# A change to a kernel

A Trainium2 kernel in raw Bass. Each change is traced through the code before it is run; then its result is given, and at the end why.

## The inputs

From the reference program:

~~~python
D_MODEL = 1024
BATCH = 1
SEQ = 256
DEPTH = 2
CHUNK = 64
N_MIXERS = 3
ALPHA = (2.0 * DEPTH) ** 0.25
BETA = (8.0 * DEPTH) ** -0.25
LN_EPS = 1e-5
RMS_EPS = 1e-6
SC_WIDTH = 3
MLA_HEADS = 8
QK_NOPE = 128
QK_ROPE = 64
V_HEAD = 128
Q_LORA = 3 * D_MODEL // 8
KV_LORA = D_MODEL // 4
ROPE_THETA = 10000.0
Q_BLOCK = 128
CONF_WIDTH = 31
D_FF = 4 * D_MODEL
N_A = len(range(0, DEPTH, N_MIXERS))
N_B = len(range(1, DEPTH, N_MIXERS))
N_C = len(range(2, DEPTH, N_MIXERS))
DEPTH_2 = 1
LEFT_CHUNKS = 8
BAND = LEFT_CHUNKS + 1
EPS = 1e-5
D_FF_2 = 2816
SSD_HEADS = 16
SSD_HEAD_DIM = 64
SSD_INNER = SSD_HEADS * SSD_HEAD_DIM
SSD_GROUPS = 2
SSD_STATE = 128
CONV_WIDTH = 4
CONV_DIM = SSD_INNER + 2 * SSD_GROUPS * SSD_STATE
ATT_HEADS = 8
ATT_HEAD_DIM = 64
ATT_INNER = ATT_HEADS * ATT_HEAD_DIM
MAX_REL = 256
MIX_WIDTH = SSD_INNER + ATT_INNER
PROJ_DIM = SSD_INNER + CONV_DIM + SSD_HEADS + 3 * ATT_INNER
_drawn_inputs = setup_inputs
def setup_inputs(seed=0):
    out = dict(first_inputs(seed))
    for name, value in second_inputs(seed + 1).items():
        if name != "x":
            out[name + "_2"] = value
    return out
def setup_inputs(seed=0):
    import zlib
    import numpy as np
    out = dict(_drawn_inputs(seed))
    spreads = {}
    factors = {'mla_g_q': 8.0,
     'mla_g_kv': 8.0,
     'ffn1_norm_2': 5.394,
     'mix_norm_2': 2.936,
     'conv_b_2': 15.315,
     'ssd_norm_2': 27.529,
     'rel_bias_2': 26.563,
     'ffn2_norm_2': 23.028,
     'final_norm_2': 22.773,
     'd_skip_2': 46.108}
    for name, (base, spread) in spreads.items():
        noise = np.random.default_rng([zlib.crc32(name.encode()), seed]).standard_normal(out[name].shape)
        drawn = base * np.exp(spread * noise) if base else spread * noise
        out[name] = __import__('jax').numpy.asarray(drawn.astype(out[name].dtype))
    for name, factor in factors.items():
        out[name] = (out[name] * factor).astype(out[name].dtype)
    return out
~~~

## The kernel

This version passes the check below. Parts that the changes do not touch are left out, as marked.

~~~python
from contextlib import ExitStack
import numpy as np
import concourse.bass as bass
from concourse import mybir
F32 = mybir.dt.float32
F32R = mybir.dt.float32r
BF16 = mybir.dt.bfloat16
ACT = mybir.ActivationFunctionType
ALU = mybir.AluOpType
AX_X = mybir.AxisListType.X
P = 128
TOKENS = 256
TILES = TOKENS // P
D = 1024
KD = D // P
HALF = 512
CHUNK_F = 256
CT = CHUNK_F // P
RING = 4
SLAB = 2048
ATTN_CHUNK = 64
# ... lines 22 to 28 left out
HEADS = 8
NOPE, ROPE, Q_LORA, KV_LORA = 128, 64, 384, 256
KQ, KKV = Q_LORA // P, KV_LORA // P
QK_SCALE = float(NOPE + ROPE) ** -0.5
SSD_HEADS, SSD_HD, SSD_GROUPS = 16, 64, 2
SSD_INNER = SSD_HEADS * SSD_HD
XBC = SSD_INNER + 2 * SSD_GROUPS * P
ATT_HD = 64
ATT_INNER = HEADS * ATT_HD
REL = 513
MIX = SSD_INNER + ATT_INNER
Z0, XBC0, DT0 = 0, SSD_INNER, SSD_INNER + XBC
Q0 = DT0 + SSD_HEADS
K0, V0 = Q0 + ATT_INNER, Q0 + 2 * ATT_INNER
MASKED = -1.0e30
SC_TAPS, XBC_TAPS = 3, 4
XT = XBC // P
ROW_SC, ROW_XBC, ROW_XBC_B = 0, SC_TAPS * KD, SC_TAPS * KD + XBC_TAPS * XT
ROWS = ROW_XBC_B + XT
C_ID, C_ALPHA, C_ANTI, C_TRI, C_AFTER, C_SWAP, C_COS, C_SIN = 0, 128, 256, 384, 512, 640, 768, 1024
# ... lines 49 to 66 left out
def two_blocks(nc, t, consts, out):
# ... lines 68 to 73 left out
    N_SG = 4 * SG_CHUNKS
# ... lines 75 to 78 left out
    S_MLA = S_FF[0] + N_FF
    S_SG = [S_FF[1] + N_FF, S_FF[1] + N_FF + N_SG + N_HY]
    S_HY = S_SG[0] + N_SG
    N_SLABS = S_SG[1] + N_SG
    width = [SLAB] * N_SLABS
    loads = [1] * N_SLABS
# ... lines 85 to 88 left out
    DQ, KV, UQ, UK, UV, WO = S_MLA, S_MLA + 2, S_MLA + 4, S_MLA + 8, S_MLA + 9, S_MLA + 10
    UQ_COLS = 2 * (NOPE + ROPE)
    KV_COLS = KV_LORA + 2 * ROPE
    for m in (DQ, DQ + 1):
        width[m] = 4 * Q_LORA
    for m in (KV, KV + 1):
# ... lines 95 to 102 stand in the diff
        landed_at.append(16 * used_dmas[m % RING])
    with ExitStack() as ctx:
        def sb(name, shape, dt=F32):
# ... lines 106 to 109 left out
        weight_hi = sb("weight_hi", [P, RING, SLAB], F32R)
        weight_lo = sb("weight_lo", [P, RING, SLAB], F32R)
        x_tok = sb("x_tok", [P, TILES, D])
        normed = sb("normed", [P, TILES, D])
        xh = sb("xh", [P, KD, TOKENS], F32R)
        xl = sb("xl", [P, KD, TOKENS], F32R)
        hh = sb("hh", [P, 2 * CT, TOKENS], F32R)
        hl = sb("hl", [P, 2 * CT, TOKENS], F32R)
        tmp_a = sb("tmp_a", [P, HALF])
        tmp_b = sb("tmp_b", [P, HALF])
# ... lines 120 to 125 left out
        rows = sb("rows", [ROWS, P])
        cols = sb("cols", [P, ROWS])
        zeros = sb("zeros", [P, HALF], BF16)
        mask_row = sb("mask_row", [1, P], BF16)
        mask_ones = sb("mask_ones", [1, ATTN_CHUNK], BF16)
# ... lines 131 to 133 left out
        rstd = sb("rstd", [P, 4])
        sumsq = sb("sumsq", [P, 4])
# ... lines 136 to 138 left out
        acc = ctx.enter_context(nc.psum_tensor("acc", [P, 4, HALF], F32))
        up = [ctx.enter_context(nc.psum_tensor(f"up{i}", [P, HALF], F32)) for i in range(4)]
        ident = cst[:, C_ID:C_ID + P]
        alpha_ident = cst[:, C_ALPHA:C_ALPHA + P]
        anti = cst[:, C_ANTI:C_ANTI + P]
        tri = cst[:, C_TRI:C_TRI + P]
        after = cst[:, C_AFTER:C_AFTER + P]
# ... lines 146 to 148 left out
        at = [0]
# ... lines 150 to 162 left out
        prob_a = take(2 * 384, 2, 384)
        v_a = normed
        latent_q = normed[:, 0, 0:2 * Q_LORA].rearrange("p (t n) -> p t n", t=TILES)
        latent_kv = normed[:, 1, 0:2 * KV_LORA].rearrange("p (t n) -> p t n", t=TILES)
        at[0] = 0
        bc_t = take(4 * TOKENS, 4, TOKENS)
        xs_t = take(8 * TOKENS, 8, TOKENS)
        hankel = xs_t
        q_b = take(4 * TOKENS, 4, TOKENS)
        k_b = take(4 * TOKENS, 4, TOKENS)
        v_b = take(TILES * HALF, TILES, HALF)
        xdt = take(TILES * D, TILES, D)
# ... lines 175 to 177 left out
        prob_b = arena[:, 0:2 * 384].rearrange("p (a b) -> p a b", a=2)
        dt_work = take(10 * 32, 10, 32)
        a_row = take(SSD_HEADS)
        dtb_row = take(SSD_HEADS)
        dskip_row = take(SSD_HEADS)
        y_tok = normed
        z_gate = (bias, xdt_end)
        def adt_tile(tile):
            return dt_work[:, 8, tile * SSD_HEADS:(tile + 1) * SSD_HEADS]
        def cum_head(tile, h):
            return dt_work[:, 4, tile * SSD_HEADS + h:tile * SSD_HEADS + h + 1]
        head_max = sb("head_max", [P, 2, HEADS, 2])
# ... lines 190 to 194 left out
        hi_done, lo_done, slab_used = sem("hi_done"), sem("lo_done"), sem("slab_used")
# ... lines 196 to 198 left out
        class Sems:
            def __init__(self, part, names):
                self.s = {n: sem(f"{part}_{n}") for n in names.split()}
            def __getitem__(self, n):
                return self.s[n]
        NORMS = 8
        norm = [Sems(f"norm{b}", "rows rstd tok" + " stat" * (b <= 4) + " resid squares" * (b >= 4)) if b else None for b in range(NORMS)]
        turned, operand_high, operand_low, acc_part = (
            sem("turned"), sem("operand_high"), sem("operand_low"), sem("acc_part"))
        sc = Sems("sc", "c_copied ch_made conv0 y_made y_hi chunk")
        mlp = [Sems(f"mlp{i}", "relu squared hidden_hi chunk") for i in range(2)]
# ... lines 210 to 218 stand in the diff
            return w.rearrange("(k p) (c f) -> p k c f", p=P, f=CHUNK_F)
        def down_chunks(w):
            return w.rearrange("(c j p) n -> p c j n", p=P, j=CT)
        def spread(v, n):
            return v.rearrange("(a n) -> a n", a=1).to_broadcast([P, n])
        def raw3(m, a, b):
            return raw[:, m % RING, 0:a * b].rearrange("p (a b) -> p a b", a=a)
        def heads(a, n=8):
            return a.rearrange("p (h d) -> p h d", h=n)
        def per_head(a, n=8):
            return a.unsqueeze(2).to_broadcast([P, n, SSD_HD])
        def mla_out(g):
            return (slice(0, P), g), up[3][:, 0:TOKENS]
# ... lines 232 to 237 stand in the diff
            def load(m, dst, src):
                sp.dma_start(dst, src).then_inc(landed[m % RING], 16)
            def place_free(m):
                if m >= RING:
                    sp.wait_ge(lo_done, m - RING + 1)
# ... lines 243 to 336 left out
            for j in range(4):
                place_free(WO + j)
                load(WO + j, raw3(WO + j, CT, D), w[:, j, :, :])
# ... lines 340 to 350 stand in the diff
                    load(s + j, raw3(s + j, KD, CHUNK_F), w[:, :, f0 + j * CHUNK_F:f0 + (j + 1) * CHUNK_F])
            w = down_chunks(t["w_out_2"][0])
            for j in range(6):
# ... lines 354 to 362 left out
        def _(pool):
            steps = [0]
            def then(ins):
                steps[0] += 1
                ins.then_inc(pool_step, 1)
                pool.wait_ge(pool_step, steps[0])
# ... lines 369 to 391 left out
                    root(rstd[:, tile:tile + 1], mean_var[:, tile, 1:2], LN_EPS).then_inc(norm[b]["rstd"], 1)
# ... lines 393 to 418 left out
            pool.dma_start(gain2[:, :], spread(t["ssd_norm_2"][0], D)).then_inc(hy["rows"], 16)
            rms_root(5)
            pool.dma_start(a_row, spread(t["a_log_2"][0], SSD_HEADS)).then_inc(hy["rows"], 16)
            pool.dma_start(dtb_row, spread(t["dt_bias_2"][0], SSD_HEADS)).then_inc(hy["rows"], 16)
            pool.dma_start(dskip_row, spread(t["d_skip_2"][0], SSD_HEADS)).then_inc(hy["rows"], 16)
# ... lines 424 to 429 stand in the diff
                pool.wait_ge(hy["xs_out"], g + 1)
                nc.gpsimd.tensor_tensor(y, y, per_head(dskip_row[:, 8 * h:8 * h + 8]), ALU.mult).then_inc(hy["y_skip"], 1)
            rel = t["rel_bias_2"][0]
# ... lines 433 to 438 stand in the diff
            rms_root(6)
            pool.wait_ge(norm[6]["tok"], 2 * TILES)
            norm_rows(7, (gain[:, :], t["final_norm_2"], D))
            rms_root(7)
        @block.scalar
        def _(act):
            steps = [0]
            def then(ins):
                steps[0] += 1
                ins.then_inc(act_step, 1)
                act.wait_ge(act_step, steps[0])
            def copy(dst, src, **kw):
                return nc.scalar.activation(dst, src, ACT.Copy, **kw)
            def round_slab(m):
                if m >= N_SLABS:
                    return
                act.wait_ge(landed[m % RING], landed_at[m])
                if m >= RING:
                    act.wait_ge(slab_used, m - RING + 1)
                copy(weight_hi[:, m % RING, 0:width[m]], raw[:, m % RING, 0:width[m]]).then_inc(hi_done, 1)
# ... lines 459 to 462 left out
            def operand_hi(b, last=None, between=False):
                def followers():
                    round_slab(last - 1 + RING)
                    round_slab(last + RING)
                for g in range(4):
                    tile, h = g // 2, g % 2
                    act.wait_ge(turned, 4 * b + g + 1)
                    copy(xh[:, 4 * h:4 * h + 4, tile * P:(tile + 1) * P],
                         up[g][:, :].rearrange("p (k n) -> p k n", k=4)).then_inc(operand_high, 1)
                    if between and g == 1:
                        followers()
                if last is not None and not between:
                    followers()
# ... lines 476 to 585 left out
                                     accum_out=sumsq[:, tile:tile + 1]).then_inc(mla["sumsq"], 1)
            round_slab(DQ + RING)
            round_slab(DQ + 1 + RING)
            for tile in range(TILES):
                act.wait_ge(mla["latent_ps"], 1 + tile)
                nc.scalar.activation((tmp_c, tmp_d)[tile][:, 0:KV_LORA], acc[:, 2 * tile + 1, 0:KV_LORA], ACT.Square,
                                     scale=float(KV_LORA) ** -0.5, accum_out=sumsq[:, 2 + tile:3 + tile])\
# ... lines 593 to 613 left out
            for j in range(4):
                if j < 3:
                    act.wait_ge(mla["k_ps"], j + 1)
                else:
                    act.wait_ge(slab_used, UK + 1)
                copy(k_nope[:, 2 * j:2 * j + 2, :], up[j][:, :].rearrange("p (h n) -> p h n", h=2))\
                    .then_inc(mla["k_out"], 1)
            round_slab(UQ + 2 + RING)
# ... lines 622 to 635 stand in the diff
                        nc.scalar.activation(prob[:, h % 2, P:384], S[:, P:384], ACT.Exp, scale=scale,
                                             bias=head_max[:, 1, h, 1:2], accum_out=head_sum[:, 0, h, 1:2])\
                            .then_inc(q["probs"], 1)
                    if 1 <= h <= HEADS:
                        g = h - 1
                        act.wait_ge(q["turned"], g + 1)
                        if g >= 2:
                            act.wait_ge(q["o_ps"], g - 1)
                        copy(prob_t[:, g % 2, :], t_bank[:, 0:384]).then_inc(q["t_out"], 1)
                    if h >= lag:
                        g = h - lag
                        act.wait_ge(q["o_ps"], g + 1)
# ... lines 648 to 654 stand in the diff
                    round_slab((UK, UV)[h - 6] + RING)
            round_slab(WO + RING)
            round_slab(WO + 1 + RING)
            operand_hi(3, WO + 3)
            mlp_part(1)
            mean_squares(4)
# ... lines 661 to 677 stand in the diff
                nc.scalar.activation(dst, (tmp_a, tmp_b)[j % 2][:, :].rearrange("p (f n) -> p f n", f=CT), ACT.Silu)\
                    .then_inc(hy["xbc"], 1)
            for j in range(6):
                act.wait_ge(slab_used, HX + j + 1)
# ... lines 682 to 684 left out
                for f in range(CT):
                    ft = CT * j + f
                    nc.scalar.activation(
                        cy[:, f * TOKENS:(f + 1) * TOKENS], up[j % 4][:, f * TOKENS:(f + 1) * TOKENS], ACT.Identity,
                        scale=cols[:, ROW_XBC + (XBC_TAPS - 1) * XT + ft:][:, 0:1],
# ... lines 690 to 694 left out
            def keys_queries(j):
                act.wait_ge(slab_used, HQK + j + 1)
                dst = (q_b, k_b)[j // 2][:, CT * (j % 2):CT * (j % 2) + CT, :]
                copy(dst, up[2 + j % 2][:, :].rearrange("p (f n) -> p f n", f=CT),
                     scale=(float(ATT_HD) ** -0.5 if j < 2 else 1.0)).then_inc(hy["qk_out"], 1)
# ... lines 700 to 704 left out
            for g in range(4):
                act.wait_ge(hy["xs_ps"], g + 1)
                copy(y_tok[:, g // 2, g % 2 * HALF:(g % 2 + 1) * HALF], acc[:, g, :]).then_inc(hy["xs_out"], 1)
            keys_queries(1)
            for g in range(SSD_GROUPS):
                act.wait_ge(hy["cb_ps"], g + 1)
# ... lines 711 to 717 stand in the diff
                    act.wait_ge(hy["seg"], 4 * (n + 1))
                    if n >= 2:
                        act.wait_ge(hy["y_ps"], n - 1)
                    nc.scalar.activation((tmp_c, tmp_d)[n % 2][:, :], (tmp_a, tmp_b)[n % 2][:, :], ACT.Exp)\
                        .then_inc(hy["exp"], 1)
# ... lines 723 to 736 left out
                act.wait_ge(hy["y_gated"], 1 + tile)
                nc.scalar.activation(z_gate[tile][:, :], y_tok[:, tile, :], ACT.Square, scale=float(D) ** -0.5,
                                     accum_out=sumsq[:, 2 + tile:3 + tile]).then_inc(hy["sumsq"], 1)
# ... lines 740 to 751 left out
        def _(dve):
            steps = [0]
            vec = nc.vector
            def then(ins):
                steps[0] += 1
                ins.then_inc(dve_step, 1)
                dve.wait_ge(dve_step, steps[0])
            def rest(dst, whole, high):
                return vec.tensor_tensor(dst, whole, high.bitcast(F32), ALU.subtract)
            def split_slab(m):
                if m >= N_SLABS:
                    return
                dve.wait_ge(hi_done, m + 1)
                w = width[m]
                rest(weight_lo[:, m % RING, 0:w], raw[:, m % RING, 0:w], weight_hi[:, m % RING, 0:w])\
                    .then_inc(lo_done, 1)
# ... lines 768 to 774 left out
            def operand_lo(b, tiles=range(TILES)):
                for tile in tiles:
                    for h in range(2):
                        g = 2 * tile + h
                        dve.wait_ge(operand_high, 4 * b + g + 1)
                        rest(xl[:, 4 * h:4 * h + 4, tile * P:(tile + 1) * P],
                             up[g][:, :].rearrange("p (k n) -> p k n", k=4),
                             xh[:, 4 * h:4 * h + 4, tile * P:(tile + 1) * P]).then_inc(operand_low, 1)
# ... lines 783 to 790 left out
            def layer_norm(b, last, rows_landed, ready, middle=None):
                for tile in range(TILES):
# ... lines 793 to 803 left out
                    for h, c in enumerate(HALVES):
                        ins = vec.scalar_tensor_tensor(x[:, c], acc[:, 2 * tile + h, :], mean_var[:, tile, 0:1], gain[:, c],
                                                       ALU.subtract, ALU.mult)
                    then(ins)
                    dve.wait_ge(norm[b]["rstd"], tile + 1)
# ... lines 809 to 820 left out
                    dve.wait_ge(norm[b]["rstd"], roots_before + tile + 1)
# ... lines 822 to 833 left out
            for c in range(SC_CHUNKS):
# ... lines 835 to 842 left out
                for back in (1, 2):
                    for f in range(CT):
                        o = f * TOKENS
                        row = ROW_SC + (SC_TAPS - 1 - back) * KD + CT * c + f
                        ins = vec.scalar_tensor_tensor(
# ... lines 848 to 936 left out
                dve.wait_ge(mla["rstd"], 2 + tile)
# ... lines 938 to 954 left out
            for j in range(4):
                if j < 2:
                    split_slab(UQ + j + RING)
                rotate(j + 1, q_rot[:, j, :])
            split_slab(UQ + 2 + RING)
# ... lines 960 to 966 stand in the diff
                        g = h - 1
                        dve.wait_ge(q["probs"], 2 * g + 2)
                        then(vec.reciprocal(head_sum[:, 1, g, :], head_sum[:, 0, g, :]))
                        for a, b, n in ((0, P, 0), (P, 384, 1)):
                            vec.tensor_scalar(prob[:, g % 2, a:b], prob[:, g % 2, a:b], head_sum[:, 1, g, n:n + 1], None,
# ... lines 972 to 980 stand in the diff
                        between()
                    for g in range(max(h - lag - (late and h == HEADS), 0), h - lag + (not late or h != HEADS - 1)):
                        dve.wait_ge(q["o_hi"], g + 1)
# ... lines 984 to 990 stand in the diff
                if h in (7, 8):
                    split_slab((UK, UV)[h - 7] + RING)
            split_slab(WO + RING)
# ... lines 994 to 1003 left out
            add_product(5, S_HY - 1, 0.5, range(3))
            rms_norm(5, gain[:, :], 0, 16, [0])
# ... lines 1006 to 1026 stand in the diff
            then(vec.tensor_tensor(z_dt, z_dt, e_dt, ALU.mult))
            then(vec.tensor_tensor(z2_dt, z_dt, z_dt, ALU.mult))
            then(vec.tensor_scalar(series, z2_dt, 1.0 / 19, None, ALU.mult))
# ... lines 1030 to 1034 left out
            for tile in range(TILES):
                sl = slice(tile * SSD_HEADS, (tile + 1) * SSD_HEADS)
                ins = vec.tensor_tensor(minus_adt[:, sl], dt[:, sl], exp_a[:, 0:SSD_HEADS], ALU.mult)
            then(ins)
            vec.tensor_scalar(adt, minus_adt, -1.0, None, ALU.mult).then_inc(hy["adt"], 1)
            for j in range(6):
                cy, ps = (tmp_a, tmp_b)[j % 2], up[j % 4]
                dve.wait_ge(hy["tap0"], CT * (j + 1))
                for back in (1, 2, 3):
                    for f in range(CT):
                        o = f * TOKENS
                        row = ROW_XBC + (XBC_TAPS - 1 - back) * XT + CT * j + f
                        ins = vec.scalar_tensor_tensor(
# ... lines 1048 to 1051 left out
                ins.then_inc(hy["conv"], 1)
                split_slab(HX + j + RING)
                if j == 4:
                    dve.wait_ge(hy["cum_ps"], 1)
# ... lines 1056 to 1061 stand in the diff
                tile, h = g // 2, g % 2
                dve.wait_ge(hy["xs_out"], g + 1)
                hd = tile * SSD_HEADS + 8 * h
                vec.tensor_tensor(heads(xdt[:, tile, h * HALF:(h + 1) * HALF]), heads(acc[:, g, :]),
                                  per_head(dt[:, hd:hd + 8]), ALU.mult).then_inc(hy["xdt"], 1)
# ... lines 1067 to 1079 left out
            for g in range(SSD_GROUPS):
                dve.wait_ge(hy["off_ps"], g + 1)
                part = (tmp_a, tmp_b)[g][:, :]
                vec.tensor_tensor(heads(part), heads(up[g][:, :]),
                                  per_head(dt_work[:, 7, SSD_HEADS + 8 * g:SSD_HEADS + 8 * g + 8]), ALU.mult)\
                    .then_inc(hy["off_taken"], 1)
            dve.wait_ge(hy["off_taken"], SSD_GROUPS)
            for g in range(SSD_GROUPS):
                y = y_tok[:, 1, g * HALF:(g + 1) * HALF]
                vec.tensor_tensor(y, y, (tmp_a, tmp_b)[g][:, :], ALU.add).then_inc(hy["y_sum"], 1)
# ... lines 1090 to 1096 stand in the diff
                y = y_tok[:, tile, g * HALF:(g + 1) * HALF]
                dve.wait_ge(hy["y_ps"], 2 * p + 2)
                vec.tensor_tensor(y, acc[:, 0, :], y, ALU.add).then_inc(hy["y_sum"], 1)
            for p in range(4):
# ... lines 1101 to 1113 stand in the diff
                    cb = cb_diag[:, 2 * g + tile:2 * g + tile + 1, :].to_broadcast([P, 4, P])
                    vec.tensor_tensor(w, w, cb, ALU.mult).then_inc(hy["seg_w"], 1)
                heads_b(2 * p + 1, lambda: split_slab(HZ + p - 1 + RING) if p in (1, 2) else None)
# ... lines 1117 to 1121 left out
                dve.wait_ge(hy["y_sum"], 4 + 2 * tile)
                dve.wait_ge(hy["z_gate"], 4 * TILES)
                vec.tensor_tensor(y, y, z_gate[tile][:, :], ALU.mult).then_inc(hy["y_gated"], 1)
# ... lines 1125 to 1128 left out
                dve.wait_ge(hy["rstd"], tile + 1)
# ... lines 1130 to 1137 left out
                     xh[:, 4 * f:4 * f + 4, tile * P:(tile + 1) * P]).then_inc(hy["y_lo"], 1)
# ... lines 1139 to 1148 left out
        def _(pe):
            mm = nc.tensor.matmul
            def weights(m, off=0):
                pe.wait_ge(lo_done, off + (m + 1))
# ... lines 1153 to 1220 left out
            def turn_tile(b, src, tile):
                if b == 0:
                    pe.wait_ge(x_landed[tile], 16)
                for h in range(2):
                    if b:
                        pe.wait_ge(norm[b]["tok"], 2 * tile + h + 1)
                    for j in range(4):
                        f = (4 * h + j) * P
                        ins = nc.tensor.transpose(up[2 * tile + h][:, j * P:(j + 1) * P], src[:, tile, f:f + P], ident)
                    ins.then_inc(turned, 1)
# ... lines 1231 to 1323 left out
            def token_product(m, dst, n, step, k_tiles, x_tile, first, last, tiles=range(TILES)):
                for tile in tiles:
                    for k in range(k_tiles):
                        c = k * step
                        cut = slice(tile * P, (tile + 1) * P)
                        ins = token_block([dst(tile)], xh[:, x_tile + k, cut], xl[:, x_tile + k, cut],
# ... lines 1330 to 1358 stand in the diff
                    ins = key_latent(j, tile)
                ins.then_inc(mla["latent_ps"], 1)
            for j in range(2):
                up_block(up[0][:, 0:TOKENS], KV + j, KV_LORA, KV_COLS, 4, 4 * j, 0, j == 0, j == 1)\
                    .then_inc(slab_used, 1)
# ... lines 1364 to 1368 left out
            for g in range(3):
                pe.wait_ge(mla["latent"], TILES if g < 2 else 2 * TILES)
                blocks = (((0, 0), (0, 1), (1, 0), (1, 1)), ((2, 0), (2, 1)), ((0, 0), (0, 1), (1, 0), (1, 1)))[g]
# ... lines 1372 to 1396 left out
            for k in range(KKV):
                for tile in range(TILES):
                    cut = slice(tile * P, (tile + 1) * P)
                    c = [slice(k * D + h * HALF, k * D + (h + 1) * HALF) for h in range(2)]
                    ins = token_block([acc[:, 2 * tile + h, :] for h in range(2)],
                                      xh[:, KQ + k, cut], xl[:, KQ + k, cut],
# ... lines 1403 to 1420 stand in the diff
                        pe.wait_ge(q["t_out"], g)
                    for n in range(3):
                        ins = nc.tensor.transpose(t_bank[:, n * P:(n + 1) * P], prob[:, g % 2, n * P:(n + 1) * P], ident)
                    ins.then_inc(q["turned"], 1)
                def outputs(g):
                    pe.wait_ge(q["t_out"], g + 1)
                    if g >= o_banks:
                        pe.wait_ge(q["o_lo"], g - o_banks + 1)
                    o = o_dst(g)
                    mm(o, v(0, g), prob_t[:, g % 2, 0:TOKENS], start=True, stop=False, skip_group_check=True)
                    mm(o[:, P:TOKENS], v(1, g), prob_t[:, g % 2, TOKENS:384], start=False, stop=True,
                       skip_group_check=True).then_inc(q["o_ps"], 1)
                def step(g, between=None):
                    if g < HEADS:
                        turn_probs(g)
                    if g + 2 < HEADS:
                        scores(g + 2)
                    if between:
                        between()
                    if g:
                        outputs(g - 1)
                return scores, step
            def mla_score(h, tile, dst):
                queries, keys = slice(tile * P, (tile + 1) * P), slice(0, (tile + 1) * P)
# ... lines 1445 to 1456 stand in the diff
            keep_warm(12)
            def values_ready():
                pe.wait_ge(mla["v0"], 1)
# ... lines 1460 to 1475 left out
            mlp_part(1, 4)
            turn(4, normed)
            glu_part(0, 5)
# ... lines 1479 to 1489 stand in the diff
                    pe.wait_ge(hy["conv"], j - 3)
# ... lines 1491 to 1496 stand in the diff
            def keys_queries(j):
                weights(HQK + j)
                if j < 2:
                    pe.wait_ge(hy["conv"], 3 + j)
                else:
                    pe.wait_ge(hy["qk_out"], j - 1)
# ... lines 1503 to 1509 stand in the diff
                for j in range(4):
                    ins = nc.tensor.transpose(acc[:, g, j * P:(j + 1) * P], xs_t[:, 4 * h + j, tile * P:(tile + 1) * P],
                                              ident)
                ins.then_inc(hy["xs_ps"], 1)
            keys_queries(1)
            pe.wait_ge(hy["xbc"], 6)
            for g in range(SSD_GROUPS):
                mm(up[g][:, 0:TOKENS], bc_t[:, g, 0:P], bc_t[:, 2 + g, :], start=True, stop=True)
                mm(up[g][:, TOKENS:384], bc_t[:, g, P:TOKENS], bc_t[:, 2 + g, P:TOKENS], start=True, stop=True)\
                    .then_inc(hy["cb_ps"], 1)
            keys_queries(2)
            pe.wait_ge(hy["cb"], 5)
            pe.wait_ge(hy["cb_act"], 2)
            for g in range(SSD_GROUPS):
# ... lines 1524 to 1540 stand in the diff
                    pe.wait_ge(hy["xdt"], 4)
                    pe.wait_ge(hy["xs_out"], 4)
                elif n % 2 == 0:
                    pe.wait_ge(hy["y_sum"], 2 + n // 2)
                pe.wait_ge(hy["seg_w"], n + 1)
                for q in range(4):
                    h = h0 + q
                    ins = mm(acc[:, 0, h % 8 * SSD_HD:(h % 8 + 1) * SSD_HD],
                             (tmp_c, tmp_d)[n % 2][:, q * P:(q + 1) * P], xdt[:, tile, h * SSD_HD:(h + 1) * SSD_HD],
                             start=True, stop=True)
                ins.then_inc(hy["y_ps"], 1)
# ... lines 1552 to 1577 stand in the diff
                token_product(HZ + p, lambda t: acc[:, 1, t * TOKENS:(t + 1) * TOKENS], CHUNK_F, CHUNK_F, KD, 0,
                              True, True).then_inc(slab_used, 1)
                scan_outputs(2 * p)
# ... lines 1581 to 1632 left out
~~~

## The check

Each version is built for the chip and then run in the instruction-level simulator with its race detector on. The run must end, and the outputs must be finite and agree with the reference within bounds. A version can fail by a data race, a semaphore race, a deadlock, NaN or inf, wrong values, a read of memory that it has not written, or a refusal by the build. The simulator fills memory that was never written with NaN and refuses most reads of bytes that still belong to an earlier tile. The race detector takes semaphore waits and drains, with what follows from them, as order. Queue order serves between TensorE's matmuls and transposes, except in the row-tile case below; on another engine it does not order a compute instruction's write after an earlier compute instruction's read, whatever the distance. It also counts as data races, when nothing orders them, two engines on one PSUM bank and 32-partition quadrant, reads included; two matmuls from different row tiles of one tiling mode into one bank and quadrant; and two Pool instructions in which different Q7 cores both read or both write the same 16 partitions, the cores being counted from each operand's start partition. A wait on an engine's compute instruction covers its earlier compute instructions. Most reads of SBUF or PSUM bytes last written under another tensor's name are refused, padding included.

## Change 1, to the kernel above

~~~diff
--- before.py
+++ after.py
@@ -95,8 +95,11 @@
         width[m], loads[m] = 4 * KV_COLS, 2
     for m in range(UQ, UQ + 4):
         width[m], loads[m] = KQ * UQ_COLS, 4
-    HV, HDT, HX, HQK, HZ, HWO = S_HY, S_HY + 2, S_HY + 3, S_HY + 9, S_HY + 13, S_HY + 17
-    width[HDT] = KD * SSD_HEADS
+    HV, HX, HQK, HZ, HWO = S_HY, S_HY + 3, S_HY + 9, S_HY + 13, S_HY + 17
+    VDT = ATT_INNER + SSD_HEADS
+    VDT_K = (range(0, 3), range(3, 6), range(6, KD))
+    for j, ks in enumerate(VDT_K):
+        width[HV + j], loads[HV + j] = len(ks) * VDT, 2
     landed_at, used_dmas = [], [0] * RING
     for m in range(N_SLABS):
         used_dmas[m % RING] += loads[m]
@@ -210,9 +213,9 @@
         glu = [Sems(f"glu{i}", "gate hidden hidden_hi chunk") for i in range(2)]
         mla = Sems("mla", "rows latent_ps sumsq rstd latent turned t_hi t_lo pe q_out swapped rotated k_ps k_out v0 v1")
         att = [Sems(f"att{i}", "scores negmax probs normed turned t_out o_ps o_hi o_lo") for i in range(2)]
-        hy = Sems("hy", "rows tap0 conv xbc dt_abs dt_exp adt qk_out v_out cum_ps cum_out decays xs_ps xs_out y_skip xdt "
-                        "hank cb_ps cb_act cb seg_ps seg exp seg_w y_ps off_ps off_taken y_sum z_gate y_gated sumsq "
-                        "rstd y_n y_ps_t y_hi y_lo")
+        hy = Sems("hy", "rows tap0 conv xbc dt_abs dt_exp adt qk_out v_out cum_ps cum_out cum_rows cum_kept cum_wide decays "
+                        "xs_ps xs_out y_skip xdt hank bias_ready cb_ps cb_act cb seg exp seg_w y_ps off_ps off_taken "
+                        "y_sum z_gate y_gated sumsq rstd y_n y_ps_t y_hi y_lo")
         def up_view(w):
             return w.rearrange("(k p) n -> p k n", p=P)
         def up_chunks(w):
@@ -232,6 +235,7 @@
         def hybrid_out(g):
             o = ATT_HD * (g % 2)
             return (slice(o, o + ATT_HD), g // 2), acc[o:o + ATT_HD, 3, 0:TOKENS]
+        cum_kept = nc.dram_tensor("cum_kept", (TILES * SSD_HEADS, P), F32, kind="Internal").ap()
         block = ctx.enter_context(nc.Block())
         @block.sync
         def _(sp):
@@ -340,11 +344,11 @@
             mlp_weights(1)
             glu_weights(0)
             w = up_view(t["w_in_2"][0])
-            for j in range(2):
+            for j, ks in enumerate(VDT_K):
                 place_free(HV + j)
-                load(HV + j, raw3(HV + j, 4, HALF), w[:, 4 * j:4 * j + 4, V0:V0 + HALF])
-            place_free(HDT)
-            load(HDT, raw3(HDT, KD, SSD_HEADS), w[:, :, DT0:DT0 + SSD_HEADS])
+                dst = raw3(HV + j, len(ks), VDT)
+                load(HV + j, dst[:, :, 0:ATT_INNER], w[:, ks[0]:ks[-1] + 1, V0:V0 + ATT_INNER])
+                load(HV + j, dst[:, :, ATT_INNER:], w[:, ks[0]:ks[-1] + 1, DT0:DT0 + SSD_HEADS])
             for s, f0, n in ((HX, XBC0, 6), (HQK, Q0, 4), (HZ, Z0, 4)):
                 for j in range(n):
                     place_free(s + j)
@@ -424,6 +428,8 @@
             pool.wait_ge(norm[5]["tok"], 2 * TILES)
             norm_rows(6, (gain[:, :], t["ffn2_norm_2"][0], D))
             pool.wait_ge(hy["rows"], 64)
+            pool.wait_ge(hy["cum_rows"], 1)
+            pool.dma_start(cum_kept, rows[0:TILES * SSD_HEADS, :]).then_inc(hy["cum_kept"], 16)
             for g in range(4):
                 tile, h = g // 2, g % 2
                 y = heads(y_tok[:, tile, h * HALF:(h + 1) * HALF])
@@ -433,6 +439,18 @@
             for h in range(HEADS):
                 window = bass.AP(rel.tensor, rel.offset + h * REL + P + 1, [[1, P], [1, TOKENS]])
                 pool.dma_start(hankel[:, h, :], window).then_inc(hy["hank"], 16)
+            pool.wait_ge(hy["cum_kept"], 16)
+            def wide_sums(n):
+                if n < 2:
+                    pool.wait_ge(hy["y_sum"], SSD_GROUPS)
+                else:
+                    pool.wait_ge(hy["exp"], n - 1)
+                four = cum_kept[4 * n:4 * n + 4, :].rearrange("(a h) l -> a (h l)", a=1).to_broadcast([P, HALF])
+                pool.dma_start((tmp_a, tmp_b)[n % 2][:, :], four).then_inc(hy["cum_wide"], 16)
+            pool.wait_ge(hy["hank"], 16 * HEADS)
+            nc.gpsimd.memset(hankel[0:ATTN_CHUNK, :, 0:ATTN_CHUNK], MASKED).then_inc(hy["bias_ready"], 1)
+            for n in range(8):
+                wide_sums(n)
             for tile in range(TILES):
                 pool.wait_ge(hy["sumsq"], tile + 1)
                 root(rstd[:, tile:tile + 1], sumsq[:, 2 + tile:3 + tile], RMS_EPS).then_inc(hy["rstd"], 1)
@@ -622,14 +640,14 @@
             round_slab(UQ + 3 + RING)
             act.wait_ge(slab_used, UV + 1)
             copy(v_a[:, 0, :].rearrange("p (h n) -> p h n", h=2), acc[:, 0:2, :]).then_inc(mla["v0"], 1)
-            def attention(i, scale, prob, s_bank, t_bank, o_hi, o_tiles, lag):
+            def attention(i, scale, prob, s_tile, t_bank, o_hi, o_tiles, lag):
                 q = att[i]
                 def step(h):
                     if h < HEADS:
                         act.wait_ge(q["negmax"], h + 1)
                         if h >= 2:
                             act.wait_ge(q["turned"], h - 1)
-                        S = s_bank[h % 2]
+                        S = s_tile(h)
                         nc.scalar.activation(prob[:, h % 2, 0:P], S[:, 0:P], ACT.Exp, scale=scale,
                                              bias=head_max[:, 1, h, 0:1], accum_out=head_sum[:, 0, h, 0:1])\
                             .then_inc(q["probs"], 1)
@@ -648,7 +666,7 @@
                         dst, src = o_tiles(g)
                         copy(o_hi(dst), src).then_inc(q["o_hi"], 1)
                 return step
-            heads_a = attention(0, QK_SCALE, prob_a, up[0:2], up[2], lambda d: xh[d[0], d[1], :], mla_out, 3)
+            heads_a = attention(0, QK_SCALE, prob_a, lambda h: up[h % 2], up[2], lambda d: xh[d[0], d[1], :], mla_out, 3)
             for h in range(HEADS + 3):
                 heads_a(h)
                 if h in (6, 7):
@@ -661,17 +679,17 @@
             operand_hi(4, S_SG[0] - 1)
             glu_part(0)
             mean_squares(5)
-            operand_hi(5, S_HY - 1)
+            operand_hi(5, S_HY - 1, between=True)
             for tile in range(TILES):
-                act.wait_ge(slab_used, HV + 2)
-                copy(v_b[:, tile, :], acc[:, tile, :]).then_inc(hy["v_out"], 1)
+                act.wait_ge(slab_used, HV + 3)
+                copy(v_b[:, tile, 0:VDT // 2], acc[:, 2 * tile, 0:VDT // 2]).then_inc(hy["v_out"], 1)
             round_slab(HV + RING)
             round_slab(HV + 1 + RING)
             act.wait_ge(hy["dt_abs"], 1)
             nc.scalar.activation(dt_work[:, 2, :], dt_work[:, 1, :], ACT.Exp).then_inc(hy["dt_exp"], 1)
             act.wait_ge(hy["rows"], 64)
             nc.scalar.activation(dt_work[:, 9, 0:SSD_HEADS], a_row, ACT.Exp).then_inc(hy["dt_exp"], 1)
-            round_slab(HDT + RING)
+            round_slab(HV + 2 + RING)
             def conv_out(j):
                 act.wait_ge(hy["conv"], j + 1)
                 dst = xs_t[:, CT * j:CT * j + CT, :] if j < 4 else bc_t[:, CT * (j - 4):CT * (j - 4) + CT, :]
@@ -711,7 +729,8 @@
                 copy(cb_off[:, g, :], up[g][:, P:2 * P]).then_inc(hy["cb_act"], 1)
             keys_queries(2)
             keys_queries(3)
-            heads_b = attention(1, 1.0, prob_b, up[2:4], acc[:, 2, :], lambda d: hh[d[0], d[1], :], hybrid_out, 3)
+            heads_b = attention(1, 1.0, prob_b, lambda h: prob_b[:, h % 2, :], acc[:, 2, :],
+                                lambda d: hh[d[0], d[1], :], hybrid_out, 3)
             for p in range(4):
                 heads_b(2 * p)
                 for n in (2 * p, 2 * p + 1):
@@ -960,7 +979,19 @@
             split_slab(UQ + 3 + RING)
             dve.wait_ge(slab_used, UV + 1)
             vec.tensor_copy(halves(v_a[:, 1, :]), acc[:, 2:4, :]).then_inc(mla["v1"], 1)
-            def attention(i, scale, prob, s_bank, o_part, o_lo, o_hi, lag, late=False):
+            def largest(h, S):
+                vec.reduce_max(head_max[:, 0, h, 0:1], S[:, 0:P], axis=AX_X)
+                then(vec.reduce_max(head_max[:, 0, h, 1:2], S[:, P:384], axis=AX_X))
+            def biased(h, S):
+                if h >= 2:
+                    dve.wait_ge(att[1]["turned"], h - 1)
+                else:
+                    dve.wait_ge(hy["bias_ready"], 1)
+                for n, (a, b) in enumerate(((0, P), (P, 384))):
+                    ins = vec.tensor_tensor_reduce(prob_b[:, h % 2, a:b], S[:, a:b], hankel[:, h, 0:b - a][:, ::-1], 1.0, MASKED,
+                                                   ALU.add, ALU.max, head_max[:, 0, h, n:n + 1])
+                then(ins)
+            def attention(i, scale, prob, s_bank, row_max, o_part, o_lo, o_hi, lag, late=False):
                 q = att[i]
                 def step(h, between=None):
                     if 1 <= h <= HEADS:
@@ -972,9 +1003,7 @@
                                               ALU.mult).then_inc(q["normed"], 1)
                     if h < HEADS:
                         dve.wait_ge(q["scores"], h + 1)
-                        S = s_bank[h % 2]
-                        vec.reduce_max(head_max[:, 0, h, 0:1], S[:, 0:P], axis=AX_X)
-                        then(vec.reduce_max(head_max[:, 0, h, 1:2], S[:, P:384], axis=AX_X))
+                        row_max(h, s_bank[h % 2])
                         vec.tensor_scalar(head_max[:, 1, h, :], head_max[:, 0, h, :], -scale, None, ALU.mult)\
                             .then_inc(q["negmax"], 1)
                     if between:
@@ -984,7 +1013,7 @@
                         dst, src = o_part(g)
                         rest(o_lo(dst), src, o_hi(dst)).then_inc(q["o_lo"], 1)
                 return step
-            heads_a = attention(0, QK_SCALE, prob_a, up[0:2], mla_out, lambda d: xl[d[0], d[1], :],
+            heads_a = attention(0, QK_SCALE, prob_a, up[0:2], largest, mla_out, lambda d: xl[d[0], d[1], :],
                                 lambda d: xh[d[0], d[1], :], 3)
             for h in range(HEADS + 3):
                 heads_a(h)
@@ -1006,21 +1035,25 @@
             add_product(5, S_HY - 1, 0.5, [3])
             split_slab(HV + 1)
             rms_norm(5, gain[:, :], 0, 16, [1])
-            operand_lo(5)
+            operand_lo(5, [0])
             followers(S_HY - 1)
+            operand_lo(5, [1])
+            dve.wait_ge(slab_used, HV + 3)
+            for tile in range(TILES):
+                vec.tensor_copy(v_b[:, tile, VDT // 2:], acc[:, 2 * tile + 1, 0:ATT_INNER - VDT // 2])\
+                    .then_inc(hy["v_out"], 1)
             split_slab(HV + RING)
             split_slab(HV + 1 + RING)
             x_dt, neg_abs, e_dt, z_dt, z2_dt, series, dt, _, adt, exp_a = [dt_work[:, i, :] for i in range(10)]
             minus_adt = z_dt
-            dve.wait_ge(slab_used, HDT + 1)
             dve.wait_ge(hy["rows"], 64)
             for tile in range(TILES):
                 sl = slice(tile * SSD_HEADS, (tile + 1) * SSD_HEADS)
-                ins = vec.tensor_tensor(x_dt[:, sl], acc[:, 2, sl], dtb_row, ALU.add)
+                ins = vec.tensor_tensor(x_dt[:, sl], acc[:, 2 * tile + 1, VDT // 2 - SSD_HEADS:VDT // 2], dtb_row, ALU.add)
             then(ins)
             then(vec.tensor_scalar(neg_abs, x_dt, -1.0, None, ALU.mult))
             vec.tensor_tensor(neg_abs, neg_abs, x_dt, ALU.min).then_inc(hy["dt_abs"], 1)
-            split_slab(HDT + RING)
+            split_slab(HV + 2 + RING)
             dve.wait_ge(hy["dt_exp"], 2)
             then(vec.tensor_scalar(z_dt, e_dt, 2.0, None, ALU.add))
             then(vec.reciprocal(z_dt, z_dt))
@@ -1056,6 +1089,8 @@
                     for tile, c in enumerate((64, 48)):
                         vec.tensor_copy(dt_work[:, 4, tile * SSD_HEADS:(tile + 1) * SSD_HEADS], acc[:, 2, c:c + SSD_HEADS])\
                             .then_inc(hy["cum_out"], 1)
+                    vec.tensor_copy(rows[0:TILES * SSD_HEADS, :], acc[0:TILES * SSD_HEADS, 2, P:2 * P])\
+                        .then_inc(hy["cum_rows"], 1)
             dve.wait_ge(hy["cum_out"], TILES)
             split_slab(HQK + RING)
             for g in range(4):
@@ -1090,7 +1125,7 @@
             dve.wait_ge(hy["y_sum"], SSD_GROUPS)
             split_slab(HQK + 3 + RING)
             dve.wait_ge(hy["cb"], 5)
-            heads_b = attention(1, 1.0, prob_b, up[2:4], hybrid_out, lambda d: hl[d[0], d[1], :],
+            heads_b = attention(1, 1.0, prob_b, up[2:4], biased, hybrid_out, lambda d: hl[d[0], d[1], :],
                                 lambda d: hh[d[0], d[1], :], 3, late=True)
             def add_scan(p):
                 g, tile = p % 2, p // 2
@@ -1101,13 +1136,11 @@
                 g, tile = p % 2, p // 2
                 heads_b(2 * p, lambda: add_scan(p - 1) if p else None)
                 for n in (2 * p, 2 * p + 1):
-                    dve.wait_ge(hy["seg_ps"], n + 1)
-                    if n >= 2:
-                        dve.wait_ge(hy["exp"], n - 1)
+                    dve.wait_ge(hy["cum_wide"], 16 * (n + 1))
                     for q in range(4):
-                        c = slice(q * P, (q + 1) * P)
-                        vec.tensor_scalar((tmp_a, tmp_b)[n % 2][:, c], up[n % 2][:, c], cum_head(tile, 4 * (n % 4) + q), 0.0,
-                                          ALU.subtract, ALU.min).then_inc(hy["seg"], 1)
+                        row = (tmp_a, tmp_b)[n % 2][:, q * P:(q + 1) * P]
+                        vec.tensor_scalar(row, row, cum_head(tile, 4 * (n % 4) + q), 0.0, ALU.subtract, ALU.min)\
+                            .then_inc(hy["seg"], 1)
                 for n in (2 * p, 2 * p + 1):
                     dve.wait_ge(hy["exp"], n + 1)
                     w = (tmp_c, tmp_d)[n % 2][:, :].rearrange("p (h l) -> p h l", h=4)
@@ -1330,29 +1363,37 @@
                                           [weight_hi[:, m % RING, c:c + n]], [weight_lo[:, m % RING, c:c + n]],
                                           first and k == 0, last and k == k_tiles - 1)
                 return ins
-            def fresh_product(b, m, dst, n, tile, middle=lambda: None):
+            def fresh_product(b, m, k_tiles, dst, n, tile, middle=lambda: None):
                 open_group = dict(skip_group_check=True)
-                blocks = [(j, 4 * j + k, slice(k * n, (k + 1) * n)) for j in range(2) for k in range(4)]
                 cut = slice(tile * P, (tile + 1) * P)
-                for j, f, c in blocks:
-                    if f % 4 == 0:
-                        pe.wait_ge(operand_high, 4 * b + 2 * tile + j + 1)
-                        weights(m + j)
-                    mm(dst, xh[:, f, cut], weight_hi[:, (m + j) % RING, c], start=f == 0, stop=False, **open_group)
-                    mm(dst, xh[:, f, cut], weight_lo[:, (m + j) % RING, c], start=False, stop=False, **open_group)
+                def pieces(j, f):
+                    at = (f - k_tiles[j][0]) * n * len(dst)
+                    return [(d, slice(at + i * n, at + (i + 1) * n)) for i, d in enumerate(dst)]
+                for j, ks in enumerate(k_tiles):
+                    weights(m + j)
+                    for f in ks:
+                        if f % 4 == 0:
+                            pe.wait_ge(operand_high, 4 * b + 2 * tile + f // 4 + 1)
+                        for d, c in pieces(j, f):
+                            mm(d, xh[:, f, cut], weight_hi[:, (m + j) % RING, c], start=f == 0, stop=False, **open_group)
+                            mm(d, xh[:, f, cut], weight_lo[:, (m + j) % RING, c], start=False, stop=False, **open_group)
                 middle()
-                for j, f, c in blocks:
-                    if f % 4 == 0:
-                        pe.wait_ge(operand_low, 4 * b + 2 * tile + j + 1)
-                    ins = mm(dst, xl[:, f, cut], weight_hi[:, (m + j) % RING, c], start=False, stop=f == 7, **open_group)
-                    if tile and f % 4 == 3:
+                for j, ks in enumerate(k_tiles):
+                    for f in ks:
+                        if f % 4 == 0:
+                            pe.wait_ge(operand_low, 4 * b + 2 * tile + f // 4 + 1)
+                        for d, c in pieces(j, f):
+                            ins = mm(d, xl[:, f, cut], weight_hi[:, (m + j) % RING, c], start=False, stop=f == KD - 1,
+                                     **open_group)
+                    if tile:
                         ins.then_inc(slab_used, 1)
+            BY_FOUR = (range(0, 4), range(4, KD))
             def key_latent(j, tile):
                 return token_product(KV + j, lambda t: acc[:, 2 * t + 1, 0:KV_LORA], KV_LORA, KV_COLS, 4, 4 * j,
                                      j == 0, j == 1, [tile])
-            fresh_product(2, DQ, acc[:, 0, 0:Q_LORA], Q_LORA, 0)
+            fresh_product(2, DQ, BY_FOUR, [acc[:, 0, 0:Q_LORA]], Q_LORA, 0)
             turn_tile(2, x_tok, 1)
-            fresh_product(2, DQ, acc[:, 2, 0:Q_LORA], Q_LORA, 1)
+            fresh_product(2, DQ, BY_FOUR, [acc[:, 2, 0:Q_LORA]], Q_LORA, 1)
             for tile in range(TILES):
                 for j in range(2):
                     weights(KV + j)
@@ -1403,18 +1444,14 @@
                                       [weight_hi[:, UV % RING, x] for x in c], [weight_lo[:, UV % RING, x] for x in c],
                                       k == 0, k == KKV - 1)
             ins.then_inc(slab_used, 1)
-            def attention(i, score, prob, v, s_bank, t_bank, o_dst, o_banks):
+            def attention(i, score, scores_read, per_head_read, prob, v, s_bank, t_bank, o_dst, o_banks):
                 q = att[i]
                 def scores(h):
                     if h >= 2:
-                        pe.wait_ge(q["probs"], 2 * (h - 2) + 2)
+                        pe.wait_ge(q[scores_read], per_head_read * (h - 1))
                     S = s_bank[h % 2]
                     score(h, 0, S[:, 0:P])
-                    mm(S[:, P - ATTN_CHUNK:P], mask_row[:, :], mask_ones[:, :], start=False, stop=True,
-                       skip_group_check=True)
-                    score(h, 1, S[:, P:384])
-                    mm(S[:, 384 - ATTN_CHUNK:384], mask_row[:, :], mask_ones[:, :], start=False, stop=True,
-                       skip_group_check=True).then_inc(q["scores"], 1)
+                    score(h, 1, S[:, P:384]).then_inc(q["scores"], 1)
                 def turn_probs(g):
                     pe.wait_ge(q["normed"], 2 * g + 2)
                     if g:
@@ -1445,12 +1482,14 @@
                 r = slice(ROPE * (h % 2), ROPE * (h % 2) + ROPE)
                 mm(dst, q_nope[:, h, queries], k_nope[:, h, keys], start=True, stop=False, skip_group_check=True)
                 mm(dst, q_rot[r, h // 2, queries], k_rot[r, keys], start=False, stop=False, skip_group_check=True)
+                return mm(dst[:, tile * P + P - ATTN_CHUNK:tile * P + P], mask_row[:, :], mask_ones[:, :], start=False,
+                          stop=True, skip_group_check=True)
             def latent_rows(c):
                 return (lambda j: xh[:, CT * c + j, :]), (lambda j: xl[:, CT * c + j, :])
             def heads_out(c):
                 pe.wait_ge(att[0]["o_lo"], CT * c + 2)
             pe.wait_ge(mla["k_out"], 4)
-            scores, step = attention(0, mla_score, prob_a, lambda kt, h: v_a[:, kt, h * P:(h + 1) * P], up[0:2], up[2],
+            scores, step = attention(0, mla_score, "probs", 2, prob_a, lambda kt, h: v_a[:, kt, h * P:(h + 1) * P], up[0:2], up[2],
                                      lambda h: up[3][:, 0:TOKENS], 1)
             scores(0)
             scores(1)
@@ -1479,11 +1518,8 @@
             keep_warm(WARM[5][0])
             turn_tile(5, normed, 0)
             keep_warm(WARM[5][1])
-            fresh_product(5, HV, acc[:, 0, :], HALF, 0, lambda: turn_tile(5, normed, 1))
-            fresh_product(5, HV, acc[:, 1, :], HALF, 1)
-            weights(HDT)
-            token_product(HDT, lambda t: acc[:, 2, t * SSD_HEADS:(t + 1) * SSD_HEADS], SSD_HEADS, SSD_HEADS, KD, 0, True, True)\
-                .then_inc(slab_used, 1)
+            fresh_product(5, HV, VDT_K, [acc[:, n, 0:VDT // 2] for n in (0, 1)], VDT // 2, 0, lambda: turn_tile(5, normed, 1))
+            fresh_product(5, HV, VDT_K, [acc[:, n, 0:VDT // 2] for n in (2, 3)], VDT // 2, 1)
             for j in range(6):
                 weights(HX + j)
                 if j >= 4:
@@ -1491,6 +1527,8 @@
                 up_product(HX + j, up[j % 4])
                 if j == 3:
                     pe.wait_ge(hy["adt"], 1)
+                    pe.wait_ge(hy["v_out"], 2 * TILES)
+                    mm(acc[0:TILES * SSD_HEADS, 2, P:2 * P], dt_work[:, 8, :], tri, start=True, stop=True)
                     mm(acc[:, 2, 32:32 + SSD_HEADS], after, adt_tile(0), start=True, stop=True)
                     mm(acc[:, 2, 32 + SSD_HEADS:64], tri, adt_tile(1), start=True, stop=True)
                     mm(acc[:, 2, 64:64 + SSD_HEADS], tri, adt_tile(0), start=True, stop=True).then_inc(hy["cum_ps"], 1)
@@ -1503,7 +1541,6 @@
                 up_product(HQK + j, up[2 + j % 2])
             keys_queries(0)
             pe.wait_ge(hy["xbc"], 4)
-            pe.wait_ge(hy["v_out"], TILES)
             pe.wait_ge(hy["decays"], 1)
             for g in range(4):
                 tile, h = g // 2, g % 2
@@ -1524,17 +1561,6 @@
                 mm(up[g][:, :], cb_off[:, g, :], xdt_end[:, g * HALF:(g + 1) * HALF], start=True, stop=True)\
                     .then_inc(hy["off_ps"], 1)
             keys_queries(3)
-            def decay_sums(n):
-                tile, h0 = n // 4, 4 * (n % 4)
-                bank = up[n % 2]
-                if n >= 2:
-                    pe.wait_ge(hy["seg"], 4 * (n - 1))
-                else:
-                    pe.wait_ge(hy["off_taken"], n + 1)
-                for q in range(4):
-                    ins = mm(bank[:, q * P:(q + 1) * P], adt_tile(tile)[:, h0 + q:h0 + q + 1].to_broadcast([P, P]),
-                             tri, start=True, stop=True)
-                ins.then_inc(hy["seg_ps"], 1)
             def scan_outputs(n):
                 tile, h0 = n // 4, 4 * (n % 4)
                 if n == 0:
@@ -1552,26 +1578,20 @@
             def hybrid_score(h, tile, dst):
                 queries, keys = slice(tile * P, (tile + 1) * P), slice(0, (tile + 1) * P)
                 r = slice(ATT_HD * (h % 2), ATT_HD * (h % 2) + ATT_HD)
-                mm(dst, q_b[r, h // 2, queries], k_b[r, h // 2, keys], start=True, stop=False, skip_group_check=True)
-                for kt in range(tile + 1):
-                    w0 = (tile - kt) * P
-                    mm(dst[:, kt * P:(kt + 1) * P], hankel[:, h, w0:w0 + P], anti, start=False, stop=False,
-                       skip_group_check=True)
-            scores, step = attention(1, hybrid_score, prob_b, lambda kt, h: v_b[:, kt, h * ATT_HD:(h + 1) * ATT_HD],
+                return mm(dst, q_b[r, h // 2, queries], k_b[r, h // 2, keys], start=True, stop=True, skip_group_check=True)
+            scores, step = attention(1, hybrid_score, "negmax", 1, prob_b, lambda kt, h: v_b[:, kt, h * ATT_HD:(h + 1) * ATT_HD],
                                      up[2:4], acc[:, 2, :],
                                      lambda h: acc[ATT_HD * (h % 2):ATT_HD * (h % 2) + ATT_HD, 3, 0:TOKENS], 2)
             for p in range(4):
                 if p == 0:
                     pe.wait_ge(hy["xdt"], 4)
                     pe.wait_ge(hy["xs_out"], 4)
-                    pe.wait_ge(hy["hank"], 16 * HEADS)
                     pe.wait_ge(hy["qk_out"], 4)
+                    pe.wait_ge(hy["off_taken"], SSD_GROUPS)
                     scores(0)
                     scores(1)
                 else:
                     step(2 * p - 1)
-                decay_sums(2 * p)
-                decay_sums(2 * p + 1)
                 weights(HZ + p)
                 if p:
                     pe.wait_ge(hy["z_gate"], 2 * p)
~~~

### Trace

1. The diff, hunk by hunk.
 - Constants: V and DT weights merge into three slabs HV..HV+2, with VDT = 528 columns and `loads` = 2.
 - Semaphores: `cum_rows cum_kept cum_wide bias_ready` are added and `seg_ps` goes. DRAM `cum_kept` [32, 128] is new.
 - SP: two loads per HV slab.
 - Pool: `rows` is stored to `cum_kept`, `hankel` gets a masked memset, and eight broadcast DMAs fill `tmp_a`/`tmp_b`.
 - ACT: `s_tile`, `operand_hi(5, between=True)`, V copies from banks 0 and 2, exp of `prob_b` in place.
 - DVE: `biased`, split `operand_lo`, V copies and dt from banks 1 and 3, `cum_rows` copy, in-place `seg`.
 - PE: generalized `fresh_product`, `scores` gating, one cum matmul into `acc[0:32, 2, 128:256]`, `decay_sums` removed, hybrid bias and mask matmuls removed.

2. Slab shapes. The HV ranges hold 3, 3 and 2 k-tiles, so widths are 1584, 1584 and 1056, all under 2048. HX stays S_HY+3, so the slab count holds. `pieces` uses `at` = (f−k0)·528 with pieces of 264. Bank 0 gets columns 0..263. Bank 1 gets 264..527, that is V in 0..247 and dt in 248..263. DVE reads `VDT // 2 - SSD_HEADS:VDT // 2` = 248:264, and V as 0:248. These agree.

3. Could `fresh_product(5)` hang, since HV+2 is needed before `turn_tile(5, normed, 1)`? ACT runs `followers()` at g = 1, rounding HV+2 (needs `slab_used` S_HY−1) and HX (needs S_HY); both come from finished slabs. DVE calls `operand_lo(5, [0])` and then `followers(S_HY - 1)`, before `operand_lo(5, [1])`. The body of that DVE helper is left out; its unchanged arguments name the same two slabs. PE then gets HV+2 and turns tile 1. `slab_used` rises once per j on tile 1, by three in all, matching `HV + 3`. The DQ call with BY_FOUR rises by two as before. No cycle.

4. Are banks 2 and 3 free for tile 1? `add_product(5, ..., [3])` precedes `rms_norm(... [1])` on DVE, and `turn_tile(5, normed, 1)` waits for that `tok`. ACT reads banks 0 and 2 while DVE reads 1 and 3. PE waits `adt` and `v_out` 4 before writing bank 2, and 4 is the total of both engines' increments. Closed.

5. Is the bias right? `hankel[p,h,c]` = rel[h, p+c+129]. Reversed over 128, column i gives rel[256+q−i]. Reversed over 256 it gives rel[384+q−i], the offset for queries 128 up. The old product with `anti` gave 256+w0+q−k, the same. The memset on partitions 0..63, columns 0..63 lands, reversed, on the last 64 keys for the first 64 queries: the former mask. The memset waits `hank` 128, the total, and DVE waits `bias_ready`.

6. `prob_b` overlaps `bc_t`. DVE writes it after `scores` 1, a PE increment behind PE's reads of `bc_t`. For h = 2 it waits `turned` 1 (head 0 turned), for h = 7 `turned` 6. PE issues `turn_probs(h-2)` before `scores(h)`, so no cycle forms. `scores` waits `negmax` h−1, after both reads of that bank. Head parity keeps one row tile per bank. MLA's wait 2·(h−1) equals the former 2·(h−2)+2.

7. Cum sums: the matmul gives row 16·tile+h with the old value, and `cum_kept[4n:4n+4]` selects the right four heads. Stored `rows` are ordered by `cum_rows`, and the DRAM read back by `cum_kept` 16, one DMA only. DVE's new copy reads bank 2, quadrant 0, after `cum_out` reaches 2. ACT's `decays` read and what it waits for are left out, so whether it meets this copy cannot be settled here.

8. Reuse of `tmp_a`/`tmp_b`: n = 0 and 1 wait `y_sum` 2, after DVE's last read of both parts. n = 2 waits `exp` 1, n = 7 waits `exp` 6, so the tile being overwritten has been consumed. Data order toward the DMA holds.

9. Order from the DMA to DVE: `pool.dma_start(...).then_inc(hy["cum_wide"], 16)` and `dve.wait_ge(hy["cum_wide"], 16 * (n + 1))`. Is each wait met only by its own DMA? Trip n = 0 passes `y_sum` 2 and issues into `tmp_a`. Trip n = 1 passes the same condition at once and issues into `tmp_b`. Nothing waits between them, so both are in flight on one semaphore. DVE waits for 16 while up to 32 increments may arrive. The Trainium skill's DMA page says a DMA's 16 comes as +1 from engines that finish independently, and that two DMAs in flight on one semaphore let the later one's early increments fill the earlier one's count. Nine from DMA 0 and seven from DMA 1 would satisfy 16 with `tmp_a` unfinished.

10. Does any later line restore order? DMA 2 waits `exp` 1, which follows `seg` 4, which follows only the wait for 16. DMA 1 may still be open then, so DMA 1 and DMA 2 can jointly meet 32. For n = 7 the wait is 128, the total, which is unambiguous, but 16 through 112 are not. The same page says sharing a queue does not order completions. The code's other multi-DMA counts shown here, `hank` 128 and `hy["rows"]` 64, are waited at their totals, and `x_landed` is split per tile, so they do not share this shape.

11. Weighing: the slab merge, bias and cum values are consistent. The `cum_wide` wait for 16 is ambiguous on every schedule, because DMAs 0 and 1 share one gate. The stale read of `tmp_a` is its data side, but the semaphore fault is the direct one. The possible bank-2 meeting of step 7 rests on unseen lines and ranks lower. The forecast is a semaphore race on `cum_wide`.

Verdict before the run: it fails with a semaphore race (chance of passing: 14 in 100).

### Result

The version failed with a semaphore race.

~~~text
SemaphoreRace: DVE (I-2431) waits for semaphore $228 hy_cum_wide >= 16, which can be met by Pool (I-586) (incremented it to 16) and also by Pool (I-588) (incremented it to 32): on hardware the wait may pass after either.
~~~

## Trying a fix

Step 9 found this: the DVE wait on hy_cum_wide for 16 counts Pool (I-586), the first broadcast DMA, while Pool (I-588), which can raise it to 32, is already in flight. A repair has to put each DMA's increments after the previous DMA's full count, at no semaphore's cost.

~~~diff
--- before.py
+++ after.py
@@ -448,4 +448,5 @@
                 four = cum_kept[4 * n:4 * n + 4, :].rearrange("(a h) l -> a (h l)", a=1).to_broadcast([P, HALF])
                 pool.dma_start((tmp_a, tmp_b)[n % 2][:, :], four).then_inc(hy["cum_wide"], 16)
+                pool.wait_ge(hy["cum_wide"], 16 * (n + 1))
             pool.wait_ge(hy["hank"], 16 * HEADS)
             nc.gpsimd.memset(hankel[0:ATTN_CHUNK, :, 0:ATTN_CHUNK], MASKED).then_inc(hy["bias_ready"], 1)
~~~

Pool now issues DMA n + 1 only after `cum_wide` holds 16 * (n + 1), so later increments follow those that each DVE wait counts, for all eight trips. Pool waits only on its own issued DMA, so no cycle forms, and no semaphore is added. The remaining risk is a hidden fault: the `cum_rows` copy out of bank 2 may meet the left-out `decays` read or the later transposes. An ACT wait on `conv` 6 likely orders it. Chance of passing: 82 in 100.

The patched version passed the check.

The run confirms that the wait added after each DMA removes the reported race and brings no deadlock; it was not run on a chip. The fault is cured with more order than needed: the DMAs into `tmp_a` and `tmp_b` no longer overlap, and Pool also waits for the last one before its `rstd` roots. The forecast's ACT wait on `conv` 6 before `decays` was a guess at left-out lines, and the pass does not prove that path. The try's "A repair has to put each DMA's increments after the previous DMA's full count" is too strict: one semaphore for `tmp_a` and one for `tmp_b` would also do, because DMA n waits for `exp` n - 1, which follows DVE's wait for DMA n - 2.

## Why change 1 failed

The deciding rule is on the Trainium skill's DMA page: up to 16 engines finish independently, so while two DMAs in flight share a semaphore, a count short of their total does not say whose data has landed. An increment that a `>=` wait did not count is safe when it is ordered after that wait or after the increments that it counted. The added Pool wait supplies the second order.

Before the change these values came from `decay_sums` on PE, whose matmuls raised `seg_ps` by one per bank in queue order, so each count named one bank. A chip could be harmed by the failing version: the page records stale data on trn2 from this pattern, and here `seg` could work on an unfinished tile (not run).

The trace in hindsight. Step 9 decided it, with the right pair, gate and counts.

Step 7 is false in "after `cum_out` reaches 2". `dve.wait_ge(hy["cum_out"], TILES)` stands after the `cum_rows` copy, which follows only `dve.wait_ge(hy["cum_ps"], 1)`.

Step 10 is false in "other multi-DMA counts shown here, `hank` 128 and `hy["rows"]` 64, are waited at their totals". `landed` is another, with two loads per HV slab, waited at the running `landed_at[m]`; the `lo_done` wait in `place_free` keeps a slot's next slab back.

"The former mask" in step 5 rests on `mask_row` contents left out, and step 3 on a left-out helper. The possible bank 2 meeting of step 7 stands unchanged in the patched version, where the checker, which counts such a meeting as a data race, reported none.

To carry over. When a change streams DMAs into alternating buffers, check whether the next DMA can issue before the earlier one's completion has been waited for; if so, a shared running count cannot tell them apart. Give each in-flight buffer its own semaphore, or wait only for the total of all the DMAs, or issue the next DMA only after a wait for the earlier one's full count, made by the issuing engine or by an engine whose later step it waits for. The last way gives up the overlap of the DMAs.
